# A change to a kernel

A Trainium2 kernel in Tile. Each change is traced through the code before it is run; then its result is given, and at the end why.

## The inputs

From the reference program:

~~~python
D_MODEL = 1024
BATCH = 1
SEQ = 1024
DEPTH = 1
HEAD_DIM = 64
D_MIX = D_MODEL
DIFF_HEADS = (3 * D_MIX) // (8 * HEAD_DIM)
DIFF_DV = HEAD_DIM
DIFF_DK = HEAD_DIM // 2
DSA_HEADS = (3 * D_MIX) // (8 * HEAD_DIM)
DSA_DH = HEAD_DIM
DSA_LATENT = 2 * HEAD_DIM
N_IDX_HEADS = 8
D_IDX = 64
DSA_TOPK_MAX = 256
RET_HEADS = D_MIX // HEAD_DIM - DIFF_HEADS - DSA_HEADS
RET_DK = HEAD_DIM
RET_DV = HEAD_DIM
RET_CHUNK = 128
Q_BLOCK = 128
ROPE_BASE = 10000.0
NORM_EPS = 1e-6
NEG = -1e30
IDX_SCALE = (N_IDX_HEADS ** -0.5) * (D_IDX ** -0.5)
IN_SIZES = (
    DIFF_HEADS * 2 * DIFF_DK,
    DIFF_HEADS * 2 * DIFF_DK,
    DIFF_HEADS * DIFF_DV,
    DSA_HEADS * DSA_DH,
    DSA_LATENT,
    N_IDX_HEADS * D_IDX,
    D_IDX,
    N_IDX_HEADS,
    RET_HEADS * RET_DK,
    RET_HEADS * RET_DK,
    RET_HEADS * RET_DV,
    D_MIX,
)
IN_COLS = sum(IN_SIZES)
kernel_name = "hymba_style_diff_dsa_retention_trunk"
_drawn_inputs = setup_inputs
def setup_inputs(seed: int = 0) -> dict:
    key = jax.random.key(seed)
    ks = jax.random.split(key, 11)
    f32 = jnp.float32
    x = jax.random.normal(ks[0], (BATCH, SEQ, D_MODEL), f32)
    attn_norm = 1.0 + 0.02 * jax.random.normal(ks[1], (DEPTH, D_MODEL), f32)
    w_in = jax.random.normal(ks[2], (DEPTH, D_MODEL, IN_COLS), f32) * D_MODEL ** -0.5
    diff_lambda = 0.1 * jax.random.normal(ks[3], (DEPTH, 4, DIFF_DK), f32)
    diff_norm = 1.0 + 0.02 * jax.random.normal(ks[4], (DEPTH, DIFF_DV), f32)
    kv_norm = 1.0 + 0.02 * jax.random.normal(ks[5], (DEPTH, DSA_LATENT), f32)
    w_uk = jax.random.normal(ks[6], (DEPTH, DSA_HEADS, DSA_DH, DSA_LATENT), f32) * DSA_LATENT ** -0.5
    w_uv = jax.random.normal(ks[7], (DEPTH, DSA_HEADS, DSA_LATENT, DSA_DH), f32) * DSA_LATENT ** -0.5
    ret_norm = 1.0 + 0.02 * jax.random.normal(ks[8], (DEPTH, RET_DV), f32)
    w_out = jax.random.normal(ks[9], (DEPTH, D_MIX, D_MODEL), f32) * (D_MIX ** -0.5) * (2 * DEPTH) ** -0.5
    final_norm = 1.0 + 0.02 * jax.random.normal(ks[10], (D_MODEL,), f32)
    return {"x": x, "attn_norm": attn_norm, "w_in": w_in, "diff_lambda": diff_lambda,
            "diff_norm": diff_norm, "kv_norm": kv_norm, "w_uk": w_uk, "w_uv": w_uv,
            "ret_norm": ret_norm, "w_out": w_out, "final_norm": final_norm}
def setup_inputs(seed=0):
    import zlib
    import numpy as np
    out = dict(_drawn_inputs(seed))
    spreads = {}
    factors = {'attn_norm': 4.254,
     'diff_lambda': 3.831,
     'diff_norm': 8.0,
     'kv_norm': 8.0,
     'ret_norm': 8.0,
     'final_norm': 2.922}
    for name, (base, spread) in spreads.items():
        noise = np.random.default_rng([zlib.crc32(name.encode()), seed]).standard_normal(out[name].shape)
        drawn = base * np.exp(spread * noise) if base else spread * noise
        out[name] = __import__('jax').numpy.asarray(drawn.astype(out[name].dtype))
    for name, factor in factors.items():
        out[name] = (out[name] * factor).astype(out[name].dtype)
    return out
~~~

## The kernel

This version passes the check below. Parts that the changes do not touch are left out, as marked.

~~~python
import math
from contextlib import ExitStack
import numpy as np
import concourse.bass as bass
import concourse.tile as tile
from concourse import mybir
from concourse.masks import make_identity
F = mybir.dt.float32
FR = mybir.dt.float32r
BF = mybir.dt.bfloat16
I32 = mybir.dt.int32
AF = mybir.ActivationFunctionType
OP = mybir.AluOpType
PSUM = bass.MemoryType.PSUM
S = 1024
D = 1024
NB = 8
KC = 8
TOPK = 256
NEG = -1e30
EPS = 1e-6
LAM_INIT = 0.8 - 0.6 * math.exp(-0.3 * 0)
# ... lines 23 to 29 stand in the diff
    trig = np.concatenate([np.cos(ang.astype(np.float64)), np.sin(ang.astype(np.float64))], 1)
    lg = np.log(1.0 - 2.0 ** (-5.0 - np.arange(4.0)))
    p = np.arange(S, dtype=np.float64)[:, None] + 1.0
    decay = np.concatenate([np.exp(p * lg), np.exp(-p * lg) * 64 ** -0.5], 1)
    return trig.astype(np.float32), decay.astype(np.float32)
def interleave(*streams):
    live = [[g, float(total), 0.0] for g, total in streams]
    while live:
        s = min(live, key=lambda v: v[2] / v[1])
        try:
            s[2] += next(s[0])
        except StopIteration:
            live.remove(s)
def drain(*gens):
    for g in gens:
        for _ in g:
            pass
class Trunk:
    def __init__(self, ctx, tc, ins, out):
        self.tc, self.nc = tc, tc.nc
        self.i, self.out = ins, out
        self.sb = ctx.enter_context(tc.tile_pool(name="sb", bufs=1))
        self.ps = ctx.enter_context(tc.tile_pool(name="ps", bufs=1, space=PSUM))
        self.n = 0
    def name(self, base):
        self.n += 1
        return f"{base}{self.n}"
    def slot(self, base, shape, dt=F):
        return self.sb.tile(shape, dt, name=self.name(base), tag="s", bufs=NSLOT)
    def const(self, base, shape, dt=F):
# ... lines 60 to 71 stand in the diff
        elif eng == "v":
            self.nc.vector.tensor_copy(out, in_)
        else:
            self.nc.gpsimd.tensor_scalar(out, in_, 1.0, 0.0, op0=OP.mult, op1=OP.add)
    def split(self, hi, lo, src, e1="a", e2="v"):
        self.cp(e1, hi, src)
        (self.nc.vector if e2 == "v" else self.nc.gpsimd).tensor_tensor(lo, src, hi.bitcast(F), OP.subtract)
    def mv(self, out, in_):
        self.nc.sync.dma_start(out.bitcast(F), in_.bitcast(F))
    def mm3(self, ps, wh, wl, xh, xl, start, stop):
        mm = self.nc.tensor.matmul
        mm(ps, wh, xh, start=start, stop=False)
        mm(ps, wh, xl, start=False, stop=False)
        mm(ps, wl, xh, start=False, stop=stop)
    def setup(self):
# ... lines 87 to 97 left out
        self.uh = self.sb.tile([128, KC, S], FR, name="uh", tag="uh")
        self.ul = self.sb.tile([128, KC, S], FR, name="ul", tag="ul")
        self.eps = self.const("eps", [128, 1])
        nc.vector.memset(self.eps, EPS)
        self.cb = self.const("cb", [128, 1024], BF)
# ... lines 103 to 115 left out
    def setup_late(self):
        nc, i = self.nc, self.i
        self.g2 = {}
        for key in ("diff_norm", "ret_norm"):
            t = self.const("c_" + key, [128, 1])
            for a in range(2):
                nc.gpsimd.dma_start(t[a * 64:(a + 1) * 64, :], i[key].rearrange("o p -> p o"))
            self.g2[key] = t
# ... lines 124 to 133 stand in the diff
        nc.scalar.activation(e, e, AF.Exp)
# ... lines 135 to 143 stand in the diff
        w = ss.shape[1]
        t = self.sb.tile([128, 4, w], F, name=self.name("rs"), tag=tag, bufs=2)
        v, r, q, z = (t[:, j] for j in range(4))
        nc.vector.tensor_scalar(v, ss, scale, EPS, op0=OP.mult, op1=OP.add)
        nc.scalar.activation(r, v, AF.Ln)
        nc.scalar.activation(r, r, AF.Exp, scale=-0.5)
        nc.vector.tensor_tensor(q, r, r, OP.mult)
        nc.vector.tensor_tensor(q, q, v, OP.mult)
# ... lines 152 to 165 stand in the diff
        pv = p.rearrange("p (k s) -> p k s", k=KC)
        sl = slice(b * 128, (b + 1) * 128)
# ... lines 168 to 181 stand in the diff
            hs += [h[:, j] for j in range(kk)]
            ls += [l[:, j] for j in range(kk)]
# ... lines 184 to 197 stand in the diff
            mm = self.nc.tensor.matmul
            mm(ps, uh, hs[k], start=k == 0, stop=False)
            mm(ps, uh, ls[k], start=False, stop=False)
# ... lines 201 to 222 stand in the diff
            sl = slice(half * 512, half * 512 + 512)
            self.split(h[:, sl], l[:, sl], ps)
        return h, l, evac
    def lazy(self, make, key, done=None):
        box = {}
        def evac(half, ps):
# ... lines 229 to 235 left out
    def idx_key(self):
        nc = self.nc
        self.kkh, self.kkl = self.slot("kkh", [128, S], FR), self.slot("kkl", [128, S], FR)
        self.iwt = self.slot("iwt", [128, S])
        self.iw = self.const("iw", [128, NB, 8])
        def evac(half, ps):
            sl = slice(half * 512, half * 512 + 512)
            self.split(self.kkh[0:64, sl], self.kkl[0:64, sl], ps[0:64])
            nc.scalar.activation(self.iwt[64:128, sl], ps[64:128], AF.Copy)
# ... lines 245 to 251 stand in the diff
                nc.vector.tensor_scalar(self.iw, p[:, :, 0:8], IDX_SCALE, None, op0=OP.mult)
        return evac
    def stack2(self, h, l):
        nc = self.nc
        out = []
        for a in range(2):
            q = self.slot("q2", [128, S], FR)
            self.mv(q[0:64], h[a * 64:(a + 1) * 64])
            self.mv(q[64:128], l[a * 64:(a + 1) * 64])
            out.append(q)
        return out
# ... lines 263 to 269 stand in the diff
                n = 128 * (b + 1)
                p = self.pS()
                for c in range(0, n, 512):
                    e = min(n, c + 512)
                    qb = q2[a][:, b * 128:(b + 1) * 128]
                    nc.tensor.matmul(p[:, c:e], qb, self.kkh[:, c:e], start=True, stop=False)
                    nc.tensor.matmul(p[:, c:e], qb, self.kkl[:, c:e], start=False, stop=True)
                rel = self.slot("rel", [128, n])
                nc.scalar.activation(rel, p[:, :n], AF.Relu)
                acc, iw = self.sc[b], self.iw[:, b, h:h + 1]
                if h == 0:
                    nc.vector.tensor_scalar(acc, rel, iw, None, op0=OP.mult)
                else:
                    nc.vector.scalar_tensor_tensor(acc, rel, iw, acc, op0=OP.mult, op1=OP.add)
                if h == 7:
                    nc.vector.tensor_tensor(acc[:, n - 128:], acc[:, n - 128:], self.cb[:, 896:], OP.add)
# ... lines 286 to 305 stand in the diff
            nc.vector.tensor_scalar(m, cnt, float(TOPK), -1.0, op0=OP.is_lt, op1=OP.mult)
            nc.vector.tensor_scalar(c, m, 1 << 30, None, op0=OP.bitwise_xor)
            yield 2.4
        for bit in range(30, -1, -1):
            nxt = (1 << bit) >> 1
            c, m, cnt = st["a"]
# ... lines 312 to 315 left out
            c, m, cnt = st["d"]
            for j, b in enumerate(gd):
                count(b, c[:, j:j + 1].bitcast(F), OP.is_ge, cnt[:, j:j + 1])
            nc.vector.tensor_scalar(m, cnt, float(TOPK), float(1 << bit), op0=OP.is_lt, op1=OP.mult)
            nc.vector.scalar_tensor_tensor(c, m, nxt, c, op0=OP.bitwise_xor, op1=OP.bitwise_xor)
            c, m, cnt = st["a"]
            nc.vector.tensor_tensor(cnt, cnt, thr, OP.is_gt)
            nc.vector.tensor_scalar(m, cnt, float(1 << bit), float(nxt), op0=OP.mult, op1=OP.add)
# ... lines 324 to 330 stand in the diff
        nc.vector.scalar_tensor_tensor(w[:, 0], cf, -1.0, cf, op0=OP.mult, op1=OP.max)
        nc.vector.tensor_scalar(w[:, 1], cnt, float(TOPK), 2.0 ** -24 * (1 + 2.0 ** -10), op0=OP.is_ge, op1=OP.mult)
        nc.vector.tensor_tensor(w[:, 0], w[:, 0], w[:, 1], OP.mult)
        nc.vector.tensor_tensor(cf, cf, w[:, 0], OP.add)
        yield 2.4
        self.bias = {0: self.cb[:, 896:], 1: self.cb[:, 768:]}
        for key, grp in (("d", gd), ("a", ga)):
            c, m, cnt = st[key]
            for j, b in enumerate(grp):
                n, T = nv[b], c[:, j:j + 1].bitcast(F)
                bias = self.const(f"bias{b}", [128, n], BF)
                gt, eq, pre = jv[:, :n], ja[:, :n], self.slot("pre", [128, n])
# ... lines 343 to 347 left out
                nc.vector.scalar_tensor_tensor(eq, pre, nd, eq, op0=OP.is_le, op1=OP.mult)
                nc.vector.tensor_tensor(eq, eq, gt, OP.add)
                nc.vector.tensor_scalar(bias, eq, -1.0, -NEG, op0=OP.add, op1=OP.mult)
                self.bias[b] = bias
                yield n / 1024 * 5
    def rms_cs(self, y, gain, ones):
# ... lines 354 to 360 stand in the diff
        nc.scalar.activation(r, r, AF.Exp, scale=-0.5)
        nc.gpsimd.tensor_tensor(sq, r, r, OP.mult)
        nc.gpsimd.tensor_tensor(sq, sq, v, OP.mult)
        nc.gpsimd.tensor_scalar(sq, sq, -0.5, 1.5, op0=OP.mult, op1=OP.add)
        nc.vector.scalar_tensor_tensor(y, y, gain, r, op0=OP.mult, op1=OP.mult)
        nc.vector.tensor_tensor(y, y, sq, OP.mult)
    def ret_evac(self, key):
        nc = self.nc
        qk = {"q": 0, "k": 4}.get(key)
        def evac(b, ps):
# ... lines 371 to 378 left out
            pv = ps.rearrange("p (h a c) -> p h a c", h=4, a=2)
# ... lines 380 to 383 left out
            dv = dst.rearrange("p (h a c) -> p h a c", h=4, a=2)
            nc.gpsimd.tensor_tensor(dv[:, :, 0], t1[:, :, 0], t2[:, :, 1], OP.subtract)
            nc.gpsimd.tensor_tensor(dv[:, :, 1], t2[:, :, 0], t1[:, :, 1], OP.add)
            sc = self.dec[:, b, qk:qk + 4][:, :, None].to_broadcast([128, 4, 64])
            d3 = dst.rearrange("p (h c) -> p h c", h=4)
            nc.gpsimd.tensor_tensor(d3, d3, sc, OP.mult)
# ... lines 390 to 416 stand in the diff
                    nc.tensor.matmul(po[c * 64:(c + 1) * 64, a], v[:, h * 64:(h + 1) * 64], at[:, c, a],
                                     start=True, stop=not b)
                if b:
# ... lines 420 to 438 stand in the diff
                yield 2.0
    def dv_evac(self):
        self.v = self.sb.tile([128, NB, 384], F, name=self.name("v"), tag="v")
        def evac(b, ps):
            self.nc.scalar.activation(self.v[:, b, :], ps, AF.Copy)
        return evac
    def stack4(self, h, l, order):
        nc = self.nc
        out = []
        for j in range(4):
            q = self.slot("st", [128, S], FR)
            for r, c in enumerate(order):
                src = h if c == "h" else l
# ... lines 452 to 481 stand in the diff
                        for c in range(2):
                            h = 2 * pair + c
# ... lines 484 to 491 stand in the diff
        sq, sk = self.stq, self.stk
# ... lines 493 to 502 stand in the diff
                for c0 in range(0, n, 512):
# ... lines 504 to 511 stand in the diff
            nc.vector.reciprocal(mx[:, 2:4], mx[:, 2:4])
            nc.vector.tensor_tensor(mx[:, 3:4], mx[:, 3:4], self.nlam, OP.mult)
# ... lines 514 to 566 stand in the diff
        nc = self.nc
        self.ck = self.slot("ck", [128, S])
        self.ckh, self.ckl = self.slot("ckh", [128, S], FR), self.slot("ckl", [128, S], FR)
        def evac(half, ps):
            sl = slice(half * 512, half * 512 + 512)
            nc.scalar.activation(self.ck[:, sl], ps, AF.Copy)
# ... lines 573 to 621 stand in the diff
                if half == 0:
                    b2["t"] = self.hl_tile("iq")
                b2["t"][2](half, ps)
# ... lines 625 to 652 stand in the diff
                    b2["t"] = self.hl_tile(key)
                b2["t"][2](half, ps)
# ... lines 655 to 684 stand in the diff
        def evac(half, ps):
            if half == 0:
# ... lines 687 to 733 stand in the diff
    from concourse.bass_utils import run_bass_kernel_spmd
    nc = bacc.Bacc("TRN2", target_bir_lowering=False, num_devices=1)
    host = {k: np.ascontiguousarray(inputs[k]) for k in _INS}
    uk = np.asarray(inputs["w_uk"])[0].transpose(2, 0, 1)
    host["w_uk_t"] = np.ascontiguousarray(np.concatenate([uk, uk], axis=2))
    host["w_uv_t"] = np.ascontiguousarray(np.asarray(inputs["w_uv"])[0].transpose(1, 0, 2).reshape(128, 384))
# ... lines 740 to 751 left out
~~~

## The check

Each version is built for the chip and then run in the instruction-level simulator with its race detector on. The run must end, and the outputs must be finite and agree with the reference within bounds. A version can fail by a data race, a semaphore race, a deadlock, NaN or inf, wrong values, a read of memory that it has not written, or a refusal by the build. The simulator fills memory that was never written with NaN and refuses most reads of bytes that still belong to an earlier tile. Tile gives a tile its slot at its first write; tiles of one tag take their slots in the order in which the code first writes them, while other ready work may be reordered; a deadlock over slots is found when the kernel is built.

## Change 1, to the kernel above

~~~diff
--- before.py
+++ after.py
@@ -23,7 +23,7 @@
 IDX_SCALE = (8 ** -0.5) * (64 ** -0.5)
 C_DQ, C_DK, C_DV, C_SQ, C_CKV, C_IQ, C_IK, C_RQ, C_RK, C_RV, C_G = (
     0, 384, 768, 1152, 1536, 1664, 2176, 2248, 2504, 2760, 3016)
-NSLOT = 23
+NSLOT = 24
 def _tables():
     inv = (np.float32(10000.0) ** (-np.arange(32, dtype=np.float32) / np.float32(32))).astype(np.float32)
     ang = (np.arange(S, dtype=np.float32)[:, None] * inv[None, :]).astype(np.float32)
@@ -60,12 +60,8 @@
         return self.sb.tile(shape, dt, name=base, tag=base)
     def pS(self):
         return self.ps.tile([128, 1024], F, name=self.name("pS"), tag="S", bufs=2)
-    def pT(self, shape=(128, 512)):
-        return self.ps.tile(list(shape), F, name=self.name("pT"), tag="T", bufs=1)
-    def pO(self, shape=(128, 512)):
-        return self.ps.tile(list(shape), F, name=self.name("pO"), tag="O", bufs=1)
-    def pG(self, shape=(128, 512)):
-        return self.ps.tile(list(shape), F, name=self.name("pG"), tag="G", bufs=2)
+    def pB(self, shape=(128, 512)):
+        return self.ps.tile(list(shape), F, name=self.name("pB"), tag="B", bufs=4)
     def cp(self, eng, out, in_):
         if eng == "a":
             self.nc.scalar.activation(out, in_, AF.Copy)
@@ -124,10 +120,10 @@
         nc.vector.tensor_scalar(self.g2["diff_norm"], self.g2["diff_norm"], 1.0 - LAM_INIT, None, op0=OP.mult)
         self.kvg = self.const("kvg", [128, 1])
         nc.gpsimd.dma_start(self.kvg, i["kv_norm"].rearrange("o p -> p o"))
-        dl = self.const("dl", [128, 4, 32])
+        dl = self.slot("dl", [128, 4, 32])
         nc.gpsimd.dma_start(dl, bass.AP(tensor=i["diff_lambda"].tensor, offset=i["diff_lambda"].offset,
                                         ap=[[0, 128], [32, 4], [1, 32]]))
-        pr = self.const("pr", [128, 2, 32])
+        pr = self.slot("pr", [128, 2, 32])
         nc.vector.tensor_tensor(pr, dl[:, 0:4:2, :], dl[:, 1:4:2, :], OP.mult)
         e = self.const("lam2", [128, 2])
         nc.vector.tensor_reduce(e, pr, axis=mybir.AxisListType.X, op=OP.add)
@@ -135,9 +131,9 @@
         self.nlam = self.const("nlam", [128, 1])
         nc.vector.tensor_tensor(self.nlam, e[:, 1:2], e[:, 0:1], OP.subtract)
         nc.vector.tensor_scalar(self.nlam, self.nlam, -LAM_INIT, None, op0=OP.add)
-        self.trig = self.const("trig", [128, NB, 64])
+        m1 = self.sb.tile([128, NB, 72], F, name="trigdec", tag="m1")
+        self.trig, self.dec = m1[:, :, 0:64], m1[:, :, 64:72]
         nc.sync.dma_start(self.trig, i["trig"].rearrange("(b p) c -> p b c", p=128))
-        self.dec = self.const("dec", [128, NB, 8])
         nc.sync.dma_start(self.dec, i["decay"].rearrange("(b p) c -> p b c", p=128))
     def rstd_small(self, ss, scale, tag):
         nc = self.nc
@@ -152,14 +148,17 @@
         nc.vector.tensor_scalar(q, q, -0.5, 1.5, op0=OP.mult, op1=OP.add)
         nc.vector.tensor_tensor(z, r, q, OP.mult)
         return z
-    def prep_u(self, b):
-        nc = self.nc
-        xt = self.x.pop(b)
+    def prep_a(self, b):
+        nc = self.nc
+        xt = self.x[b]
         junk = self.slot("junk", [128, 1024], BF)
         ss = self.sb.tile([128, 1], F, name=self.name("ss"), tag="ss", bufs=2)
         nc.scalar.activation(junk, xt, AF.Square, accum_out=ss)
         r = self.rstd_small(ss, 1.0 / D, "rs1")
         nc.vector.scalar_tensor_tensor(xt, xt, r, self.gb, op0=OP.mult, op1=OP.mult)
+    def prep_b(self, b):
+        nc = self.nc
+        xt = self.x.pop(b)
         p = self.pS()
         for k in range(KC):
             nc.tensor.transpose(p[:, k * 128:(k + 1) * 128], xt[:, k * 128:(k + 1) * 128], self.ident)
@@ -168,14 +167,18 @@
         self.split(self.uh[:, :, sl], self.ul[:, :, sl], pv)
     def wload(self, c0, w):
         nc = self.nc
-        kk = 1024 // w
-        if w == 384:
-            kk = 2
-        hs, ls = [], []
+        kk = 2 if w == 384 else 1024 // w
+        raws = []
         for k0 in range(0, KC, kk):
             raw = self.slot("wr", [128, kk, w])
             nc.sync.dma_start(raw, self.i["w_in"][0, k0 * 128:(k0 + kk) * 128, c0:c0 + w].rearrange(
                 "(k p) c -> p k c", p=128))
+            raws.append(raw)
+        return raws, kk, w
+    def wsplit(self, ld):
+        raws, kk, w = ld
+        hs, ls = [], []
+        for raw in raws:
             h = self.slot("wh", [128, kk, w], FR)
             l = self.slot("wl", [128, kk, w], FR)
             self.split(h, l, raw, "g", "g")
@@ -184,14 +187,14 @@
         return hs, ls
     def gemm_b(self, w, half, evac):
         hs, ls = w
-        ps = self.pG()
+        ps = self.pB()
         sl = slice(half * 512, half * 512 + 512)
         for k in range(KC):
             self.mm3(ps, hs[k], ls[k], self.uh[:, k, sl], self.ul[:, k, sl], k == 0, k == KC - 1)
         evac(half, ps)
     def gemm_a(self, w, width, b, evac):
         hs, ls = w
-        ps = self.pG((128, width))
+        ps = self.pB((128, width))
         sl = slice(b * 128, (b + 1) * 128)
         for k in range(KC):
             uh, ul = self.uh[:, k, sl], self.ul[:, k, sl]
@@ -201,22 +204,51 @@
             mm(ps, ul, hs[k], start=False, stop=k == KC - 1)
         evac(b, ps)
     def gemm(self, units):
-        pend = {}
-        pend[0] = self.wload(units[0][1], units[0][2])
-        for n, (kind, c0, width, evac) in enumerate(units):
+        raw, w = {}, {}
+        N = len(units)
+        def load(n):
+            if n < N and n not in raw:
+                raw[n] = self.wload(units[n][1], units[n][2])
+        def split(n):
+            if n < N and n not in w:
+                load(n)
+                w[n] = self.wsplit(raw[n])
+        split(0)
+        load(1)
+        split(1)
+        yield 0.0
+        for half in range(2):
+            for n in range(2):
+                self.gemm_b(w[n], half, units[n][3])
+                if half == 1:
+                    self.labels.add(units[n][4])
+                yield 5.2
+            if half == 0:
+                load(2)
+        for n in range(2, N):
+            kind, c0, width, evac, label = units[n]
+            w.pop(n - 1, None)
+            split(n)
             if kind == "b":
                 for half in range(2):
-                    if half == 0 and n + 1 < len(units):
-                        pend[n + 1] = self.wload(units[n + 1][1], units[n + 1][2])
-                    self.gemm_b(pend[n], half, evac)
+                    if half == 0:
+                        load(n + 1)
+                    else:
+                        split(n + 1)
+                    self.gemm_b(w[n], half, evac)
+                    if half == 1:
+                        self.labels.add(label)
                     yield 5.2
             else:
                 for b in range(NB):
-                    if b == (0 if width == 256 else 5) and n + 1 < len(units):
-                        pend[n + 1] = self.wload(units[n + 1][1], units[n + 1][2])
-                    self.gemm_a(pend[n], width, b, evac)
+                    if b == 3:
+                        load(n + 1)
+                    if b == 5:
+                        split(n + 1)
+                    self.gemm_a(w[n], width, b, evac)
+                    if b == NB - 1:
+                        self.labels.add(label)
                     yield 24 * max(width / 512 * 0.216, 0.108)
-            del pend[n]
     def hl_tile(self, base):
         h, l = self.slot(base + "h", [128, S], FR), self.slot(base + "l", [128, S], FR)
         def evac(half, ps):
@@ -245,7 +277,7 @@
             if half == 1:
                 self.mv(self.kkh[64:128], self.kkh[0:64])
                 self.mv(self.kkl[64:128], self.kkl[0:64])
-                p = self.pT((128, NB, 64))
+                p = self.pB((128, NB, 64))
                 for b in range(NB):
                     nc.tensor.transpose(p[:, b], self.iwt[64:128, b * 128:(b + 1) * 128],
                                         self.ident[64:128, 64:128])
@@ -263,7 +295,14 @@
     def idx_scores(self, t, q2):
         nc = self.nc
         if t == 0:
-            self.sc = {b: self.slot("sc", [128, 128 * (b + 1)]) for b in range(2, NB)}
+            big = [self.sb.tile([128, 2048], F, name=self.name("scb"), tag="pt", bufs=2) for _ in range(2)]
+            self.sc = {2: self.slot("sc", [128, 384])}
+            for t_, grp in zip(big, ((7, 6), (5, 4, 3))):
+                o = 0
+                for b in grp:
+                    n = 128 * (b + 1)
+                    self.sc[b] = t_[:, o:o + n]
+                    o += n
         for a in range(2):
             h = 2 * t + a
             for b in range(NB - 1, 1, -1):
@@ -286,20 +325,20 @@
                 yield n / 1024 * 1.2
     def topk(self):
         nc = self.nc
-        gd, ga = (7, 4, 2), (6, 5, 3)
+        gd, ga = (7, 2), (6, 5, 4, 3)
         nv = {b: 128 * (b + 1) for b in range(2, NB)}
         sc = self.sc
         jv, ja = self.slot("jv", [128, 1024], BF), self.slot("ja", [128, 1024], BF)
         st = {}
-        thr = self.const("thr", [128, 3])
+        thr = self.const("thr", [128, len(ga)])
         for j, b in enumerate(ga):
             nc.vector.memset(thr[:, j:j + 1], float(nv[b] - 2 * TOPK + 1))
         def count(b, t, op, cnt):
             nc.vector.tensor_scalar(jv[:, :nv[b]], sc[b], t, 0.0, op0=op, op1=OP.add, accum_out=cnt)
         for key, grp in (("d", gd), ("a", ga)):
-            c = self.const("tk_c" + key, [128, 3], I32)
-            m = self.const("tk_m" + key, [128, 3], I32)
-            cnt = self.const("tk_n" + key, [128, 3])
+            c = self.const("tk_c" + key, [128, len(grp)], I32)
+            m = self.const("tk_m" + key, [128, len(grp)], I32)
+            cnt = self.const("tk_n" + key, [128, len(grp)])
             st[key] = (c, m, cnt)
             for j, b in enumerate(grp):
                 count(b, 0.0, OP.is_ge, cnt[:, j:j + 1])
@@ -324,7 +363,7 @@
             nc.vector.tensor_tensor(c, m, c, OP.bitwise_xor)
             yield 1.6
         c, m, cnt = st["a"]
-        w = self.const("tk_w", [128, 2, 3])
+        w = self.const("tk_w", [128, 2, len(ga)])
         for j, b in enumerate(ga):
             count(b, c[:, j:j + 1].bitcast(F), OP.is_gt, cnt[:, j:j + 1])
         cf = c.bitcast(F)
@@ -354,7 +393,7 @@
         nc = self.nc
         sq, v, r = (self.slot(q, [128, 512]) for q in ("sq", "va", "ra"))
         nc.scalar.activation(sq, y, AF.Square)
-        p = self.pT()
+        p = self.pB()
         nc.tensor.matmul(p, ones, sq, start=True, stop=True)
         nc.vector.tensor_scalar(v, p, EPS, None, op0=OP.add)
         nc.scalar.activation(r, v, AF.Ln)
@@ -390,27 +429,43 @@
         return evac
     def retention(self):
         nc = self.nc
-        st = self.const("rst", [128, 2, 128])
+        st = self.slot("rst", [128, 2, 128])
         oc = [self.slot("oc", [128, S]) for _ in range(2)]
         self.y[6], self.y[7] = oc
-        for b in range(NB):
-            q, k, v = (self.__dict__["r" + key][b // 4][:, b % 4, :] for key in "qkv")
-            p = self.pT((128, 4, 128))
+        tl = {}
+        def view(key, b):
+            return self.__dict__["r" + key][b // 4][:, b % 4, :]
+        def s1(b):
+            q, k, v = (view(key, b) for key in "qkv")
+            p = self.pB((128, 4, 128))
             for a in range(2):
                 nc.tensor.transpose(p[:, a], q[:, a * 128:(a + 1) * 128], self.ident)
                 nc.tensor.transpose(p[:, 2 + a], k[:, a * 128:(a + 1) * 128], self.ident)
             qkt = self.slot("qkt", [128, 4, 128])
             nc.scalar.activation(qkt, p, AF.Copy)
-            yield 1.0
+            tl["qkt", b] = qkt
+        def s2(b):
+            qkt = tl["qkt", b]
             pa = self.pS().rearrange("p (c a s) -> p c a s", c=2, a=4)
             for h in range(4):
                 r = slice(64 * (h % 2), 64 * (h % 2) + 64)
                 nc.tensor.matmul(pa[:, h % 2, h // 2], qkt[r, 2 + h // 2], qkt[r, h // 2], start=True, stop=True)
-            at = self.slot("at", [128, 2, 2, 128])
+            kv = self.slot("atkv", [128, 6, 128])
+            at = kv[:, 0:4].rearrange("p (c a) s -> p c a s", c=2)
             nc.vector.tensor_tensor(at, pa[:, :, 0:2], self.ct[:, None, None, :].to_broadcast([128, 2, 2, 128]),
                                     OP.mult)
-            yield 1.0
-            po = self.pO((128, 2, 128))
+            tl["at", b] = at
+            if b < NB - 1:
+                k, v = view("k", b), view("v", b)
+                pk = self.pB((128, 2, 128))
+                for a in range(2):
+                    nc.tensor.matmul(pk[:, a], k[:, a * 128:(a + 1) * 128], v[:, a * 128:(a + 1) * 128],
+                                     start=True, stop=True)
+                nc.vector.tensor_tensor(kv[:, 4:6], pk, self.bm[:, None, :].to_broadcast([128, 2, 128]), OP.mult)
+                tl["kv", b] = kv[:, 4:6]
+        def s3(b):
+            qkt, at, v = tl.pop(("qkt", b)), tl.pop(("at", b)), view("v", b)
+            po = self.pB((128, 2, 128))
             for a in range(2):
                 for c in range(2):
                     h = 2 * a + c
@@ -420,19 +475,17 @@
                     nc.tensor.matmul(po[:, a], st[:, a], qkt[:, a], start=False, stop=True)
             for a in range(2):
                 nc.scalar.activation(oc[a][:, b * 128:(b + 1) * 128], po[:, a], AF.Copy)
-            yield 1.0
             if b < NB - 1:
-                pk = self.pO((128, 2, 128))
-                for a in range(2):
-                    nc.tensor.matmul(pk[:, a], k[:, a * 128:(a + 1) * 128], v[:, a * 128:(a + 1) * 128],
-                                     start=True, stop=True)
-                kv = self.slot("kv", [128, 2, 128])
-                nc.vector.tensor_tensor(kv, pk, self.bm[:, None, :].to_broadcast([128, 2, 128]), OP.mult)
+                kv = tl.pop(("kv", b))
                 if b == 0:
                     nc.gpsimd.tensor_copy(st, kv)
                 else:
                     nc.gpsimd.tensor_tensor(st, st, kv, OP.add)
-                yield 1.0
+        for t in range(NB + 2):
+            for f, d in ((s1, 0), (s2, 1), (s3, 2)):
+                if 0 <= t - d < NB:
+                    f(t - d)
+                    yield 1.0
         for half in range(2):
             for a in range(2):
                 self.rms_cs(oc[a][:, half * 512:half * 512 + 512], self.g2["ret_norm"], self.bd)
@@ -452,30 +505,29 @@
                 self.mv(q[r * 32:(r + 1) * 32], src[j * 32:(j + 1) * 32])
             out.append(q)
         return out
-    def attend(self, pair, front, GB=2):
+    def attend(self, pair, scores, soft, lag, GB=2):
         nc = self.nc
         steps = [(g, a, i) for g in range(NB // GB - 1, -1, -1) for a in range(2)
                  for i in range(g * GB, g * GB + GB)]
-        pend = None
-        pts = {}
+        pend, pts = [], {}
         W = GB * 128
-        for s in steps + [None]:
+        for s in steps + [None] * lag:
             if s:
-                p = front(s[1], s[2])
-            if pend:
-                (g, a, i), pr = pend
+                sp = scores(s[1], s[2])
+            if len(pend) == lag or not s:
+                (g, a, i), pr = pend.pop(0)
                 if (g, a) not in pts:
                     pts[g, a] = self.sb.tile([128, NB, W], F, name=self.name("pt"), tag="pt", bufs=2)
                 pt = pts[g, a]
                 qo = (i - g * GB) * 128
                 for k0 in range(0, i + 1, 4):
                     nk = min(4, i + 1 - k0)
-                    t = self.pT((128, 4, 128))
+                    t = self.pB((128, 4, 128))
                     for k in range(nk):
                         nc.tensor.transpose(t[:, k], pr[:, (k0 + k) * 128:(k0 + k + 1) * 128], self.ident)
                     self.cp("a", pt[:, k0:k0 + nk, qo:qo + 128], t[:, :nk])
                 if a == 1 and i == g * GB + GB - 1:
-                    o = self.pO((128, W))
+                    o = self.pB((128, W))
                     n = g * GB + GB
                     for k in range(n):
                         lo = max(0, (k - g * GB) * 128)
@@ -484,8 +536,9 @@
                             nc.tensor.matmul(o[c * 64:(c + 1) * 64, lo:], self.v[:, k, h * 64:(h + 1) * 64],
                                              pts[g, c][:, k, lo:], start=k == 0, stop=k == n - 1,
                                              skip_group_check=True)
-                    yield ("pv", g, o)
-            pend = (s, p) if s else None
+                    yield (g, o)
+            if s:
+                pend.append((s, soft(s[1], s[2], sp)))
             yield None
     def diff(self, pair):
         nc = self.nc
@@ -493,10 +546,9 @@
         sc = 32 ** -0.5
         y = self.slot("y", [128, S])
         self.y[pair] = y
-        def front(a, i):
+        def scores(a, i):
             n = 128 * (i + 1)
-            P = []
-            mx = self.sb.tile([128, 4], F, name=self.name("mx"), tag="mx", bufs=4)
+            ps = []
             for c in range(2):
                 j = 2 * a + c
                 p = self.pS()
@@ -504,8 +556,15 @@
                     e = min(n, c0 + 512)
                     nc.tensor.matmul(p[:, c0:e], sq[j][:, i * 128:(i + 1) * 128], sk[j][:, c0:e],
                                      start=True, stop=True)
+                ps.append(p)
+            return ps
+        def soft(a, i, ps):
+            n = 128 * (i + 1)
+            P = []
+            mx = self.sb.tile([128, 4], F, name=self.name("mx"), tag="mx", bufs=6)
+            for c in range(2):
                 t = self.slot("pp", [128, n])
-                nc.vector.tensor_tensor_reduce(t, p[:, :n], self.cb[:, 1024 - n:], -sc, 3e38, OP.add, OP.min,
+                nc.vector.tensor_tensor_reduce(t, ps[c][:, :n], self.cb[:, 1024 - n:], -sc, 3e38, OP.add, OP.min,
                                                mx[:, c:c + 1])
                 nc.scalar.activation(t, t, AF.Exp, bias=mx[:, c:c + 1], scale=-1.0, accum_out=mx[:, 2 + c:3 + c])
                 P.append(t)
@@ -514,53 +573,64 @@
             nc.gpsimd.tensor_scalar(P[0], P[0], mx[:, 2:3], 1.0, op0=OP.mult, op1=OP.mult)
             nc.vector.scalar_tensor_tensor(P[1], P[1], mx[:, 3:4], P[0], op0=OP.mult, op1=OP.add)
             return P[1]
-        done = []
         GB = 2
-        for ev in self.attend(pair, front, GB):
+        for ev in self.attend(pair, scores, soft, 1, GB):
             if ev:
-                _, g, o = ev
+                g, o = ev
                 self.cp("a", y[:, g * GB * 128:(g + 1) * GB * 128], o)
-                done.append(g)
                 half = g * GB // 4
                 if g * GB % 4 == 0:
                     self.rms_cs(y[:, half * 512:half * 512 + 512], self.g2["diff_norm"], self.bd)
             else:
                 yield 1.5
-    def dsa(self, pair):
+    def dsa(self, pair, done=None):
         nc = self.nc
         q2 = self.q2
         def keys(h):
             kh, kl = self.slot("kh", [128, S], FR), self.slot("kl", [128, S], FR)
             for half in range(2):
-                p = self.pT()
+                p = self.pB()
                 sl = slice(half * 512, half * 512 + 512)
-                self.mm3(p, self.ukh[:, h], self.ukl[:, h], self.ckh[:, sl], self.ckl[:, sl], True, True)
+                self.mm3(p, self.uk[:, 0, h], self.uk[:, 1, h], self.ckh[:, sl], self.ckl[:, sl], True, True)
                 self.split(kh[:, sl], kl[:, sl], p)
             return kh, kl
-        kk = [keys(2 * pair + a) for a in range(2)]
-        def front(a, i):
+        kk = [keys(a) for a in range(2)]
+        if pair < 2:
+            self.uk_load(pair + 1)
+        def scores(a, i):
             n = 128 * (i + 1)
             p = self.pS()
-            mx = self.sb.tile([128, 4], F, name=self.name("mx"), tag="mx", bufs=4)
             qb = q2[a][:, i * 128:(i + 1) * 128]
             for c0 in range(0, n, 512):
                 e = min(n, c0 + 512)
                 nc.tensor.matmul(p[:, c0:e], qb, kk[a][0][:, c0:e], start=True, stop=False)
                 nc.tensor.matmul(p[:, c0:e], qb, kk[a][1][:, c0:e], start=False, stop=True)
+            return p
+        def soft(a, i, p):
+            n = 128 * (i + 1)
+            mx = self.sb.tile([128, 4], F, name=self.name("mx"), tag="mx", bufs=6)
             t = self.slot("pp", [128, n])
             nc.vector.tensor_tensor_reduce(t, p[:, :n], self.bias[i], -0.125, 3e38, OP.add, OP.min, mx[:, 0:1])
             nc.scalar.activation(t, t, AF.Exp, bias=mx[:, 0:1], scale=-1.0, accum_out=mx[:, 1:2])
             nc.vector.reciprocal(mx[:, 1:2], mx[:, 1:2])
             nc.gpsimd.tensor_scalar(t, t, mx[:, 1:2], 1.0, op0=OP.mult, op1=OP.mult)
             return t
+        yield 0.0
         GB = 2
         c = 3 + pair
-        if c not in self.y:
+        gated = c in self.y
+        if not gated:
             self.y[c] = self.slot("y", [128, S])
-        for ev in self.attend(pair, front, GB):
+        for ev in self.attend(pair, scores, soft, 2, GB):
             if ev:
-                _, g, o = ev
-                self.cp("a", self.y[c][:, g * GB * 128:(g + 1) * GB * 128], o)
+                g, o = ev
+                y = self.y[c][:, g * GB * 128:(g + 1) * GB * 128]
+                if gated:
+                    nc.vector.tensor_tensor(y, o, y, OP.mult)
+                else:
+                    self.cp("a", y, o)
+                if done:
+                    done(g)
             else:
                 yield 1.5
     def ckv_evac(self):
@@ -573,49 +643,54 @@
             self.rms_cs(self.ck[:, sl], self.kvg, self.od)
             self.split(self.ckh[:, sl], self.ckl[:, sl], self.ck[:, sl])
         return evac
+    def up_load(self):
+        nc, i = self.nc, self.i
+        raw = self.slot("uvr", [128, 384])
+        nc.sync.dma_start(raw, i["w_uv_t"])
+        uv = self.sb.tile([128, 2, 384], FR, name="uv", tag="m1")
+        self.uvh, self.uvl = uv[:, 0], uv[:, 1]
+        self.split(self.uvh, self.uvl, raw, "g", "g")
+    def uk_load(self, pair):
+        nc, i = self.nc, self.i
+        raw = self.slot("ukr", [128, 2, 128])
+        nc.sync.dma_start(raw, i["w_uk_t"][:, 2 * pair:2 * pair + 2, :])
+        uk = self.sb.tile([128, 2, 2, 128], FR, name=self.name("uk"), tag="uk")
+        self.split(uk[:, 0], uk[:, 1], raw, "g", "g")
+        self.uk = uk
     def kv_up(self):
-        nc, i = self.nc, self.i
-        raw = self.slot("ukr", [128, 6, 128])
-        nc.sync.dma_start(raw, i["w_uk_t"])
-        self.ukh = self.sb.tile([128, 6, 128], FR, name="ukh", tag="ukh")
-        self.ukl = self.sb.tile([128, 6, 128], FR, name="ukl", tag="ukl")
-        self.split(self.ukh, self.ukl, raw, "g", "g")
-        raw2 = self.slot("uvr", [128, 384])
-        nc.sync.dma_start(raw2, i["w_uv_t"])
-        uvh, uvl = self.slot("uvh", [128, 384], FR), self.slot("uvl", [128, 384], FR)
-        self.split(uvh, uvl, raw2, "g", "g")
         self.v = self.sb.tile([128, NB, 384], F, name=self.name("v"), tag="v")
         for b in range(NB):
             sl = slice(b * 128, (b + 1) * 128)
-            p = self.pG((128, 384))
-            self.mm3(p, self.ckh[:, sl], self.ckl[:, sl], uvh, uvl, True, True)
+            p = self.pB((128, 384))
+            self.mm3(p, self.ckh[:, sl], self.ckl[:, sl], self.uvh, self.uvl, True, True)
             self.cp("a", self.v[:, b, :], p)
     def gate_evac(self, c):
         nc = self.nc
         def evac(half, ps):
-            y = self.y[c][:, half * 512:half * 512 + 512]
+            sl = slice(half * 512, half * 512 + 512)
             e = self.slot("ge", [128, 512])
             nc.scalar.activation(e, ps, AF.Exp, scale=-1.0)
-            nc.vector.tensor_tensor(y, ps, y, OP.mult)
+            if half == 0:
+                fresh[0] = c not in self.y
+                if fresh[0]:
+                    self.y[c] = self.slot("y", [128, S])
+            y = self.y[c][:, sl]
+            if fresh[0]:
+                nc.vector.tensor_copy(y, ps)
+            else:
+                nc.vector.tensor_tensor(y, ps, y, OP.mult)
             nc.scalar.activation(e, e, AF.Ln, bias=1.0)
             nc.scalar.activation(e, e, AF.Exp, scale=-1.0)
             nc.gpsimd.tensor_tensor(y, y, e, OP.mult)
+        fresh = [None]
         return evac
     def run(self):
         nc = self.nc
         self.y, self.g = {}, {}
         self.setup()
-        for b in range(NB):
-            self.prep_u(b)
-        self.setup_late()
         self.bm = self.const("bm", [128, 128])
         nc.vector.tensor_scalar(self.bm, self.bd, 64.0, None, op0=OP.mult)
-        key = self.idx_key
-        box = {}
-        def key_evac(half, ps):
-            if half == 0:
-                box["e"] = key()
-            box["e"](half, ps)
+        self.iq2, self.hl = {}, {}
         def q_evac(t):
             b2 = {}
             def evac(half, ps):
@@ -625,28 +700,7 @@
                 if half == 1:
                     self.iq2[t] = self.stack2(b2["t"][0], b2["t"][1])
             return evac
-        self.iq2 = {}
-        G = self.gemm([("b", C_IK, 128, key_evac)] + [("b", C_IQ + 128 * t, 128, q_evac(t)) for t in range(4)])
-        for _ in range(4):
-            next(G)
-        for t in range(4):
-            if t < 3:
-                interleave((self.idx_scores(t, self.iq2[t]), 9.4), (self.take(G, 2), 10.4))
-            else:
-                drain(G, self.idx_scores(t, self.iq2[t]))
-        dvb = {}
-        def dv_evac(b, ps):
-            if b == 0:
-                dvb["e"] = self.dv_evac()
-            dvb["e"](b, ps)
-        G = self.gemm([("a", C_RQ, 256, self.ret_evac("q")), ("a", C_RK, 256, self.ret_evac("k")),
-                       ("a", C_RV, 256, self.ret_evac("v"))])
-        T = self.topk()
-        interleave((G, 62.0), (self.take(T, 48), 48.0 * 1.2))
-        interleave((self.retention(), 36.0), (T, 40.0))
-        G = self.gemm([("a", C_DV, 384, dv_evac)])
-        drain(G)
-        def st_evac(key, order):
+        def hl_evac(key):
             b2 = {}
             def evac(half, ps):
                 if half == 0:
@@ -655,30 +709,81 @@
                 if half == 1:
                     self.hl[key] = b2["t"]
             return evac
-        self.hl = {}
+        def dv_evac(b, ps):
+            if b == 0:
+                dvb["e"] = self.dv_evac()
+            dvb["e"](b, ps)
+        dvb = {}
+        def B(label, c0, evac):
+            return ("b", c0, 128, evac, label)
+        def gt(c):
+            return B(f"g{c}", C_G + 128 * c, self.gate_evac(c))
         def dqk(p):
-            return [("b", C_DQ + 128 * p, 128, st_evac("dq", None)), ("b", C_DK + 128 * p, 128, st_evac("dk", None))]
+            return [B(f"dq{p}", C_DQ + 128 * p, hl_evac("dq")), B(f"dk{p}", C_DK + 128 * p, hl_evac("dk"))]
+        def sqt(p):
+            return B(f"sq{p}", C_SQ + 128 * p, hl_evac("sq"))
+        units = [B("ik", C_IK, self.lazy2(self.idx_key))]
+        units += [B(f"iq{t}", C_IQ + 128 * t, q_evac(t)) for t in range(4)]
+        units += [("a", C_DV, 384, dv_evac, "dv"), ("a", C_RQ, 256, self.ret_evac("q"), "rq"),
+                  ("a", C_RK, 256, self.ret_evac("k"), "rk"), ("a", C_RV, 256, self.ret_evac("v"), "rv")]
+        units += dqk(0) + [gt(6)] + dqk(1) + [gt(7)] + dqk(2) + [gt(0), gt(1)]
+        units += [B("ckv", C_CKV, self.lazy2(self.ckv_evac)), sqt(0), gt(2), sqt(1), gt(3), gt(4), sqt(2), gt(5)]
+        self.labels = set()
+        G = self.gemm(units)
         def stacks():
             self.stq = self.stack4(self.hl["dq"][0], self.hl["dq"][1], "hlhl")
             self.stk = self.stack4(self.hl["dk"][0], self.hl["dk"][1], "hhll")
             self.hl.clear()
-        drain(self.gemm(dqk(0)))
+        def run(k):
+            for _ in range(k):
+                next(G)
+        self.prep_a(0)
+        self.prep_a(1)
+        next(G)
+        for b in range(4):
+            self.prep_b(b)
+            self.prep_a(b + 2)
+        run(1)
+        for b in range(4, 6):
+            self.prep_a(b + 2)
+            self.prep_b(b)
+        run(1)
+        self.setup_late()
+        for b in range(6, 8):
+            self.prep_b(b)
+        run(2)
+        for t in range(4):
+            interleave((self.idx_scores(t, self.iq2[t]), 9.4),
+                       (self.until(G, f"iq{t + 1}" if t < 3 else "dv"), 10.4 if t < 3 else 20.0))
+        T = self.topk()
+        def some(g, n):
+            for _ in range(n):
+                yield next(g)
+        interleave((self.until(G, "rv"), 62.0), (some(T, 34), 55.0))
+        interleave((self.until(G, "dk0"), 21.0), (self.retention(), 25.0), (T, 70.0))
+        self.up_load()
+        self.uk_load(0)
         stacks()
-        for p in range(3):
-            units = dqk(p + 1) if p < 2 else [("b", C_CKV, 128, self.lazy2(self.ckv_evac)),
-                                              ("b", C_SQ, 128, st_evac("sq", None))]
-            interleave((self.diff(p), 17 * 1.5), (self.gemm(units), 10.4 * len(units)))
-            if p < 2:
-                stacks()
+        drain(self.until(G, "g6"))
+        interleave((self.diff(0), 25.0), (self.until(G, "dk1"), 21.0))
+        stacks()
+        drain(self.until(G, "g7"))
+        interleave((self.diff(1), 25.0), (self.until(G, "dk2"), 21.0))
+        stacks()
+        drain(self.until(G, "g0"))
+        interleave((self.diff(2), 25.0), (self.until(G, "sq0"), 31.0))
         self.kv_up()
-        for p in range(3):
+        def stack_q():
             self.q2 = self.stack2(self.hl["sq"][0], self.hl["sq"][1])
             self.hl.clear()
-            units = [("b", C_G + 128 * c, 128, self.gate_evac(c)) for c in ((0, 1, 2, 6), (7, 3), (4,))[p]]
-            if p < 2:
-                units.append(("b", C_SQ + 128 * (p + 1), 128, st_evac("sq", None)))
-            interleave((self.dsa(p), 17 * 1.5), (self.gemm(units), 10.4 * len(units)))
-        drain(self.gemm([("b", C_G + 640, 128, self.gate_evac(5))]))
+        stack_q()
+        interleave((self.dsa(0), 25.0), (self.until(G, "sq1"), 26.0))
+        stack_q()
+        interleave((self.dsa(1), 25.0), (self.until(G, "sq2"), 31.0))
+        stack_q()
+        drain(G)
+        self.out_weights()
+        drain(self.dsa(2))
         self.project()
     def lazy2(self, make):
         b2 = {}
@@ -687,47 +792,54 @@
                 b2["e"] = make()
             b2["e"](half, ps)
         return evac
-    def take(self, g, n):
-        for _ in range(n):
-            try:
-                yield next(g)
-            except StopIteration:
-                return
+    def until(self, g, label):
+        while label not in self.labels:
+            yield next(g)
+    def out_weights(self):
+        nc, i = self.nc, self.i
+        self.woh = self.sb.tile([128, KC, D], FR, name="woh", tag="uh")
+        self.wol = self.sb.tile([128, KC, D], FR, name="wol", tag="ul")
+        for k in range(KC):
+            raw = self.slot("wo", [128, D])
+            nc.sync.dma_start(raw, i["w_out"][0, k * 128:(k + 1) * 128, :])
+            self.split(self.woh[:, k], self.wol[:, k], raw, "g", "g")
     def project(self):
         nc, i = self.nc, self.i
         yh, yl = {}, {}
-        woh = self.sb.tile([128, KC, D], FR, name="woh", tag="uh")
-        wol = self.sb.tile([128, KC, D], FR, name="wol", tag="ul")
-        for k in range(KC):
-            raw = self.slot("wo", [128, D])
-            nc.sync.dma_start(raw, i["w_out"][0, k * 128:(k + 1) * 128, :])
-            self.split(woh[:, k], wol[:, k], raw, "g", "g")
-        for c in range(8):
+        woh, wol = self.woh, self.wol
+        for c in (6, 7, 0, 1, 2, 3, 4, 5):
             yh[c], yl[c] = self.slot("yh", [128, S], FR), self.slot("yl", [128, S], FR)
             self.split(yh[c], yl[c], self.y[c])
             del self.y[c]
         fn = self.slot("fn", [128, D])
         nc.sync.dma_start(fn, bass.AP(tensor=i["final_norm"].tensor, offset=i["final_norm"].offset,
                                       ap=[[0, 128], [1, 1024]]))
+        xs = {}
+        def load(b):
+            if b < NB:
+                xs[b] = self.slot("xr", [128, D])
+                nc.sync.dma_start(xs[b], i["x"][0, b * 128:(b + 1) * 128, :])
+        load(0)
+        load(1)
         for b in range(NB):
-            xt = self.slot("xr", [128, D])
-            nc.sync.dma_start(xt, i["x"][0, b * 128:(b + 1) * 128, :])
-            p = self.pS()
+            load(b + 2)
+            xt = xs.pop(b)
             sl = slice(b * 128, (b + 1) * 128)
             for dh in range(2):
                 ds = slice(dh * 512, dh * 512 + 512)
-                for k in range(KC):
+                p = self.pB()
+                for n, k in enumerate((6, 7, 0, 1, 2, 3, 4, 5)):
                     mm = nc.tensor.matmul
-                    mm(p[:, ds], yh[k][:, sl], woh[:, k, ds], start=k == 0, stop=False)
-                    mm(p[:, ds], yh[k][:, sl], wol[:, k, ds], start=False, stop=False)
-                    mm(p[:, ds], yl[k][:, sl], woh[:, k, ds], start=False, stop=k == KC - 1)
-                nc.vector.tensor_tensor(xt[:, ds], p[:, ds], xt[:, ds], OP.add)
+                    mm(p, yh[k][:, sl], woh[:, k, ds], start=n == 0, stop=False)
+                    mm(p, yh[k][:, sl], wol[:, k, ds], start=False, stop=False)
+                    mm(p, yl[k][:, sl], woh[:, k, ds], start=False, stop=n == KC - 1)
+                nc.vector.tensor_tensor(xt[:, ds], p, xt[:, ds], OP.add)
             junk = self.slot("junk", [128, 1024], BF)
             ss = self.sb.tile([128, 1], F, name=self.name("ss"), tag="ss", bufs=2)
             nc.scalar.activation(junk, xt, AF.Square, accum_out=ss)
             r = self.rstd_small(ss, 1.0 / D, "rs1")
             nc.vector.scalar_tensor_tensor(xt, xt, r, fn, op0=OP.mult, op1=OP.mult)
-            nc.sync.dma_start(self.out[0, sl, :], xt)
+            nc.scalar.dma_start(self.out[0, sl, :], xt)
 _INS = ["x", "attn_norm", "w_in", "diff_lambda", "diff_norm", "kv_norm", "ret_norm", "w_out", "final_norm"]
 def kernel(**inputs):
     import concourse.bacc as bacc
~~~

### Trace

**Step 1. The diff, hunk by hunk.**
- `NSLOT` goes from 23 to 24. PSUM tags T, O and G (1, 1 and 2 bufs) become `pB`, tag "B", 4 bufs.
- `dl`, `pr` and `rst` become slots. `trig` and `dec` become views of one tile of tag "m1", which `uv` reuses.
- `prep_u` splits into `prep_a`/`prep_b`, and `wload` into `wload`/`wsplit`. `gemm` becomes one long generator with labels.
- `sc` for blocks 3..7 moves into two "pt" tiles. The topk groups become `(7, 2)` and `(6, 5, 4, 3)`.
- Retention becomes three pipelined stages. `attend` gets `scores`, `soft` and a lag.
- `dsa` loads `uk` per pair and gains a `gated` path. `gate_evac` gains a `fresh` path.
- `run` is reordered around one `G`. Output weights load early, and `project` uses `pB`.

**Step 2. Space.**
PSUM: S takes 2 × 4 KiB (4 banks) and B takes 4 × 2 KiB (4 banks), which makes 8 banks. The widest `pB` shapes, `(128, 4, 128)` and `(128, NB, 64)`, are 512 fp32, one bank.

SBUF deltas: one slot adds 4096 bytes. `ukh`+`ukl` 6144 become `uk` 2048. `trig`+`dec` 2304 become m1 at max(2304, 3072) = 3072. `dl`, `pr` and `rst` free 1792. Two `mx` buffers add about 64. The net is near −960 bytes, so space does not grow.

**Step 3. Start of the run.**
The first `next(G)` stops at `yield 0.0` with w0 and w1 split. `prep_b(0..3)` fills `uh` columns 0:512, then `run(1)` does half 0 of ik, which reads only those. The second `run(1)` is half 0 of iq0. `prep_b(6)` and `prep_b(7)` precede `run(2)`, which does both halves 1. `prep_a(7)` runs before `prep_b(7)`. `setup_late` comes before any use of `trig`, `nlam` or `g2`. The order holds.

**Step 4. Scores and topk.**
`big[0]` holds 1024+896 = 1920 columns and `big[1]` 768+640+512 = 1920, both within 2048. The "pt" tiles of `diff` come only after T has drained. Could `some(T, 34)` run T dry and raise? T yields at least 2 (one per key) + 31 bits + 1 = 34, then 6 for the biases, so 34 fits. `thr`, `cnt` and `w` all take `len(ga)` = 4. Lines 312 to 315 are left out.

**Step 5. Retention.**
At trip t it runs s1(t), s2(t−1), s3(t−2). s3(0) writes `st` by copy. s3(1) reads it in `po` before adding kv(1), the old order. At the last trip t=9 only s3(7) runs, and it has no kv to pop. m1 is rewritten by `up_load` after "dk0", past the last `ret_evac`.

**Step 6. Do 24 slots suffice?**
During dq0/retention/topk, at G's second step (fraction 0.248), live are r tiles 5, qkt 3, atkv 1, st 1, oc 2, jv/ja 2, sc 1, w9 2, raw 1, dq h/l 2 and w10 2, a total of 22.

In `diff(2)` at sq0 half 1: y 5, st 4, ck h/l 2, sq h/l 2, w20 2, raw 1, w21 2 and pp 1, a total of 19.

In `dsa(1)` at sq2 half 1: y 7, ck h/l 2, q2 1, kh/kl 2, h/l 2, w25 2, raw 1, w26 2 and pending pp 2, a total of 21. In `project`: yh/yl 16, fn 1, xr 3 and junk 1, which is 21. No printed point exceeds 24, though setup's hidden slots are not seen.

**Step 7. PSUM rotation.**
Each `pB` tile has its reader traced soon after it. `o` is yielded and copied by the caller before the next `pB`. In `diff`, two `pS` are written by `scores` and consumed by `soft` in the same trip. No cycle follows.

**Step 8. Gate against attention, per column block.**
Question: does each y tile get its two factors in a legal order?

- c=0,1,2,6,7: `diff` or retention writes y completely, then the gate multiplies. Good.
- c=3: `dsa(0)` runs with `until(G, "sq1")`, which emits g2 and sq1. y[3] is finished before g3. Good.
- c=5: `drain(G)` emits g5 first, `fresh[0]` is true, and `dsa(2)` finds `gated`. `tensor_tensor(y, o, y, OP.mult)` has one PSUM input. Good.
- c=4: `interleave((self.dsa(1), 25.0), (self.until(G, "sq2"), 31.0))` emits g3, **g4** and sq2 while `dsa(1)` works on c = 4.

**Step 9. c=4 by hand.**
`interleave` takes `min(live, key=...)`, and on a tie the first stream. `dsa(1)` runs to `yield 0.0` and its progress stays 0. The tie selects it again. Now `gated = c in self.y` is False for 4, and `self.y[c] = self.slot("y", [128, S])` puts the name in the dict before G moves.

G's steps start at fractions 0, 0.168, 0.335, 0.503, 0.671 and 0.839. The third, at 0.335, is g4 half 0. In `gate_evac(4)`, `fresh[0] = c not in self.y` gives False, so the branch taken is `nc.vector.tensor_tensor(y, ps, y, OP.mult)` with y = columns 0:512.

Who has written those columns? `attend` goes g = 3, 2, 1, 0 with lag 2 and 0.06 per trip. The g=3 output (768:1024) is copied at trip 5, about 0.30. The g=2 output (512:768) comes at trip 9, about 0.54. g=1 and g=0, which are 256:512 and 0:256, come at trips 13 and 17. So at g4 half 0 no instruction has written columns 0:512. They hold whatever the slot's earlier tile left.

Could reordering rescue it? Tile derives dependencies from trace order, so the later `cp("a", y, o)` is placed after the gate's read, not before. Half 1 at 0.503 likewise reads 512:768 before trip 9. No schedule supplies the data.

**Step 10. What follows it.**
Later `self.cp("a", y, o)` overwrites 0:768 with ungated output, so values would also be wrong, but the illegal read comes earlier in execution.

**Step 11. Remaining places.**
`uk_load(pair + 1)` follows the `keys` matmuls that read `uk`. `out_weights` reuses tags uh/ul after `drain(G)`. `project` accumulates 24 matmuls per `pB` bank, with start at n=0 and stop at n=7. All close.

**Step 12. Weighing.**
The read in step 9 is fixed by trace order and occurs on every schedule. It touches a slot's bytes that y[4] never wrote, which the simulator refuses as an earlier tile's data. NaN or wrong values would only follow it. A slot deadlock is possible with 24 slots but not shown. The forecast is a failure by reading unwritten memory.

Verdict before the run: it reads memory that it has not written, or goes out of bounds (chance of passing: 4 in 100).

### Result

The version read memory that it had not written, or went out of bounds.

~~~text
RuntimeError: Attempt to read data for sbuf tensor y983_5616 (id: 609) accessed memory that's potentially conflicting with
  - wh941_5451 (line 58, 
~~~

## Trying a fix

Step 9 found this fault. `y983_5616` in the message is y[4], the slot that `dsa(1)` names; `wh941_5451` is the weight tile that held those bytes earlier. Line 58 is cut off before its owner is clear. The repair must put g4 after all of `dsa(1)`.

~~~diff
--- before.py
+++ after.py
@@ -728,5 +728,5 @@
                   ("a", C_RK, 256, self.ret_evac("k"), "rk"), ("a", C_RV, 256, self.ret_evac("v"), "rv")]
         units += dqk(0) + [gt(6)] + dqk(1) + [gt(7)] + dqk(2) + [gt(0), gt(1)]
-        units += [B("ckv", C_CKV, self.lazy2(self.ckv_evac)), sqt(0), gt(2), sqt(1), gt(3), gt(4), sqt(2), gt(5)]
+        units += [B("ckv", C_CKV, self.lazy2(self.ckv_evac)), sqt(0), gt(2), sqt(1), gt(3), sqt(2), gt(4), gt(5)]
         self.labels = set()
         G = self.gemm(units)
~~~

`until(G, "sq2")` now emits only g3 and sq2; `drain(G)` emits g4 after y[4] is complete, then g5 as the fresh gate before `dsa(2)`. The sq2 lookahead splits g4 instead of g5, and its count is 24 slots. During the drain about 18 are live. A second fault in `dsa(2)` or `project`, which have not yet run, remains possible, but their printed order holds. Chance of passing: 88 in 100.

The patched version passed the check.

The run confirms that g4 after `dsa(1)` passes; it was not run on a chip. This cures the fault and gives up the overlap of g4 with `dsa(1)`. "must put g4 after all" is too strong: g4 finished before `dsa(1)` would also serve, through `fresh` and `gated`. "about 18 are live" recounts to 16. The owner of line 58 can be read from the printed code: counted from the top, it is the `return self.sb.tile(...)` of `slot`, which makes every tile of tag "s". The weight `31.0` beside `dsa(1)` now covers 20.8 and could be adjusted.

## Why change 1 failed

Membership in `self.y` says that a tile exists, not that it is written; the check adds that the simulator refuses most reads of bytes that the tile has not yet written, this `tensor_tensor` read included. In the passing kernel before the change, g4 ran beside `dsa(2)`, after `dsa(1)` had finished.

By the code a chip is harmed too (not run): the gate is applied to stale weights, and `self.cp("a", y, o)` then overwrites 0:768 ungated.

The trace in hindsight. The forecast was right. Steps 8 and 9 decided it, by the true cause, and their fractions recount as written. The sums of 22, 19 and 21 slots and the −960 bytes also come out. One detail of step 4 is wrong: `cnt` takes `len(grp)`, which is 4 for "a" but 2 for "d", so not every `cnt` takes `len(ga)`; the verdict did not rest on it. The first result settles that the build got past slots and space, so the possible slot deadlock of step 12 did not arise. The patched version's pass shows no second fault in `dsa(2)` or `project`. Steps 4 and 6 left lines 312 to 315 and setup's hidden slots open; the verdict did not rest on them.

To carry over. When a change picks between "write first" and "combine" by whether a tile is already in a dictionary, and the two producers are interleaved, find the step at which the key is inserted, and check that every column the combine reads has been written before that read in the order of the trace.
